# A change to a kernel

A Trainium2 kernel in Tile for eight cores. Each change is traced through the code before it is run; then its result is given, and at the end why.

## The inputs

From the reference program:

~~~python
D_MODEL = 1024
BATCH = 1
SEQ = 1024
DEPTH = 1
GRID_W = 64
CTX_LEN = 256
RET_HEADS = 4
RET_DK = 128
RET_DV = 128
RET_CHUNK = 128
GLA_HEADS = 4
GLA_DK = 64
GLA_DV = 128
GLA_RANK = 16
GLA_TAU = 16.0
GLA_CHUNK = 64
RET_WIDTH = RET_HEADS * RET_DV
GLA_WIDTH = GLA_HEADS * GLA_DV
D_MIX = RET_WIDTH + GLA_WIDTH
D_FF = 2816
N_MOD = 9
ROPE_BASE = 10000.0
EPS = 1e-6
IN_WIDTHS = (RET_HEADS * RET_DK, RET_HEADS * RET_DK, RET_WIDTH, RET_WIDTH,
             GLA_HEADS * GLA_DK, GLA_HEADS * GLA_DK, GLA_WIDTH, GLA_WIDTH, GLA_RANK, GLA_RANK)
IN_COLS = sum(IN_WIDTHS)
IN_SPLITS = tuple(int(v) for v in np.cumsum(IN_WIDTHS)[:-1])
kernel_name = "hybrid_retention_gla_macaron_dit"
~~~

The reference program's inputs, by name, type and shape, before any split over the cores:

~~~text
x: bfloat16 [1, 1024, 1024]
c: bfloat16 [1, 1024]
ctx: bfloat16 [1, 256, 1024]
c_ctx: bfloat16 [1024]
ada_w: bfloat16 [1, 1024, 9216]
ada_b: bfloat16 [1, 9216]
norm1_w: bfloat16 [1, 1024]
ffn1_w1: bfloat16 [1, 1024, 2816]
ffn1_w3: bfloat16 [1, 1024, 2816]
ffn1_w2: bfloat16 [1, 2816, 1024]
norm2_w: bfloat16 [1, 1024]
w_in: bfloat16 [1, 1024, 3616]
ret_decay_f: bfloat16 [1, 4]
ret_decay_b: bfloat16 [1, 4]
ret_norm_w: bfloat16 [1, 512]
gla_gate_w_f: bfloat16 [1, 16, 256]
gla_gate_b_f: bfloat16 [1, 256]
gla_gate_w_b: bfloat16 [1, 16, 256]
gla_gate_b_b: bfloat16 [1, 256]
gla_norm_w: bfloat16 [1, 512]
w_out: bfloat16 [1, 1024, 1024]
norm3_w: bfloat16 [1, 1024]
ffn2_w1: bfloat16 [1, 1024, 2816]
ffn2_w3: bfloat16 [1, 1024, 2816]
ffn2_w2: bfloat16 [1, 2816, 1024]
final_norm_w: bfloat16 [1024]
~~~

## The kernel

This version passes the check below. Parts that the changes do not touch are left out, as marked.

~~~python
import numpy as np
import ml_dtypes
import concourse.bass as bass
from concourse import mybir
from concourse.libnrt import PhysicalAddress, get_dma_mask_from_physical, logical_to_physical_core_id
BF = mybir.dt.bfloat16
F32 = mybir.dt.float32
ACTF = mybir.ActivationFunctionType
OP = mybir.AluOpType
POOL = mybir.EngineType.Pool
ACT = mybir.EngineType.Activation
PE = mybir.EngineType.PE
DVE = mybir.EngineType.DVE
GROUPS = [list(range(8))]
EPS = 1e-6
NF = 11
CHUNKS = [(0, 2), (2, 2), (4, 2), (6, 2), (8, 3)]
CLAMP = 43.0
SYNC = mybir.DependencyInfo(mybir.DependencyClass.Sync, mybir.DependencyReason.DATA)
_SHARE = [
    ("krt", "qrt"),
    ("eR", "scG"),
# ... lines 23 to 39 left out
TAGS = {n: g[0] for g in _SHARE for n in g}
def input_shard_spec():
    return {
        "ffn1_w1": (None, None, "hbm"),
        "ffn1_w3": (None, None, "hbm"),
        "ffn1_w2": (None, "hbm", None),
        "ffn2_w1": (None, None, "hbm"),
        "ffn2_w3": (None, None, "hbm"),
        "ffn2_w2": (None, "hbm", None),
    }
def _consts():
# ... lines 51 to 76 left out
    c["rb"] = (t < i) / 16.0
    c["m1"] = np.where(tb == ib, t <= i, True) * 1.0
    j64 = np.arange(64)[None, :]
    c["m2"] = ((t % 64) >= j64) * 1.0
# ... lines 81 to 95 left out
    f["col"] = np.concatenate([127 - t, t, 31 - t % 32, t % 32, (t < 64) * 0.125, (t >= 64) * 0.125, np.tile(np.concatenate([np.arange(8) * 32, np.arange(8) * 128]), (128, 1))], axis=1)
# ... lines 97 to 103 left out
    n = np.arange(1024)
    fr = 10000.0 ** (-np.arange(32, dtype=np.float64) / 32)
    ar = (n // 64)[:, None] * fr
    ac = (n % 64)[:, None] * fr
    rope = np.concatenate(
        [np.cos(ar), np.cos(ar), np.cos(ac), np.cos(ac), -np.sin(ar), np.sin(ar), -np.sin(ac), np.sin(ac)], axis=1
    ).astype(ml_dtypes.bfloat16)
    return cb, off, cf, foff, rope
def _phys(arm, r):
    l0 = arm.logical % 128 - arm.logical % 8
    return PhysicalAddress.from_phys(logical_to_physical_core_id(l0 + r, arm.node_id_4 & 1, trn_type="TRN2"))
def kernel(tc, ins, outs):
# ... lines 116 to 125 left out
    with contextlib.ExitStack() as es:
# ... lines 127 to 130 left out
        def T(shape, dt, name, pool=None, **kw):
            return (pool or cur[0]).tile(shape, dt, name=name, tag=TAGS.get(name, name), **kw)
        def PS(shape, dt=F32, tag="mm", bufs=4):
            return ps.tile(shape, dt, name=tag, tag=tag, bufs=bufs)
# ... lines 135 to 144 left out
        cc = es.enter_context(
            tc.collective(
                replica_groups=GROUPS,
                shared_outs=[x[:] for x in (mrec1, mrec2, yrec, crec, arec, srec, hrec, zrec, full)],
                sems=14,
            )
        )
        S_M1, S_M2, S_Y, S_C, S_A, S_S, S_H, *S_X = cc.sems
        S_Z, S_F = S_X[0:2], S_X[2:6]
        def bcast(dst, src, sem, between=None, **pat):
            inc = cc.remote_dma_broadcast_einops(dst[:], src[:], remote_sem=sem, **pat)
            if between is not None:
                between()
            cc.wait_inc(sem, inc, acquire=[dst[:]])
        def preload(name):
            nc.scalar.preload_act_table_set(name)
        LNEXP = "natural_log_exp_and_others"
        SILU = "silu_and_others"
        def pair(dst, src, sem):
            for arm in tc.SwitchCoreId([POOL], n=128):
                ph = arm.pa.phys
                pa = PhysicalAddress.from_phys(ph ^ 1)
                cc.remote_dma(
                    dst[:], src[:], remote_sem=sem, pid=pa.pnc, routing_id=pa.rid,
                    dma_engine_mask=get_dma_mask_from_physical(ph, ph ^ 1),
                )
            cc.wait_inc(sem, 16, acquire=[dst[:]])
        cb = T([128, cb_np.shape[1]], BF, "cbt")
        cf = T([128, cf_np.shape[1]], F32, "cft")
        def CB(k, a=0, b=None):
            o, n = OFF[k]
            return cb[:, o + a : o + (n if b is None else b)]
        def CF(k, a=0, b=None):
            o, n = FOFF[k]
            return cf[:, o + a : o + (n if b is None else b)]
# ... lines 180 to 187 left out
        def bulk(dst, src, depth=4):
            i = nc.sync.dma_start(out=dst, in_=src)
            if len(chain) >= depth:
                tc.add_manual_dep(i.ins, chain[-depth].ins.name, SYNC, reason="bounded prefetch")
            for g in gates:
                tc.add_manual_dep(i.ins, g.ins.name, SYNC, reason="exchange first")
            gates.clear()
            chain.append(i)
# ... lines 196 to 210 left out
        for lo, hi, nm in ((0, 72, "ada_b"), (72, 80, "norm1_w"), (80, 88, "norm2_w"), (88, 96, "norm3_w"), (96, 100, "ret_norm_w"), (100, 104, "gla_norm_w")):
            nc.gpsimd.dma_start(out=vp[lo:hi, :], in_=ins[nm][0].rearrange("(a b) -> a b", b=128))
        def load_w13(which):
            w1 = ins[which + "_w1"][0].rearrange("(k p) n -> p k n", p=128)
            w3 = ins[which + "_w3"][0].rearrange("(k p) n -> p k n", p=128)
            r = []
            for ci, (f0, fn) in enumerate(CHUNKS):
                t1 = sb.tile([128, 8, fn * 128], BF, name=f"{which}w1_{ci}", tag=f"w1_{ci}")
                t3 = sb.tile([128, 8, fn * 128], BF, name=f"{which}w3_{ci}", tag=f"w3_{ci}")
                for kk in (0, 4):
                    dep = 4 if which == "ffn1" and len(chain) > 6 else 2
                    bulk(t1[:, kk : kk + 4, :], w1[:, kk : kk + 4, f0 * 128 : (f0 + fn) * 128], dep)
                    bulk(t3[:, kk : kk + 4, :], w3[:, kk : kk + 4, f0 * 128 : (f0 + fn) * 128], dep)
# ... lines 224 to 226 left out
        def load_w2(which):
            w2 = ins[which + "_w2"][0].rearrange("(k p) n -> p k n", p=128)
            if which == "ffn1":
                t = T([128, NF, 1024], BF, "ffn1w2")
            else:
                t = sb.tile([128, NF, 1024], BF, name="ffn2w2", tag="winC")
            for f in range(NF):
                bulk(t[:, f, :], w2[:, f, :])
            return t
# ... lines 236 to 240 left out
        for kk in range(0, 8, 2):
            i = nc.sync.dma_start(out=ada28[:, kk : kk + 2, 0:896], in_=ada[:, kk : kk + 2, bass.ds(pid * 896 + 2048, 896)])
            tc.add_manual_dep(i.ins, chain[-4].ins.name, SYNC, reason="bounded prefetch")
# ... lines 244 to 249 left out
        winB = sb.tile([128, 8, 1024], BF, name="winB")
        winC = sb.tile([128, 8, 1568], BF, name="winC", tag="winC")
        wind = ins["w_in"][0].rearrange("(k p) n -> p k n", p=128)
        def load_win():
            for k in range(8):
                bulk(winC[:, k, :], wind[:, k, 2048:3616])
            for h in range(2):
                for k in range(0, 8, 2):
                    bulk(winA[:, h, k : k + 2, :], wind[:, k : k + 2, 512 + 512 * h : 1024 + 512 * h])
            for k in range(0, 8, 2):
                bulk(winB[:, k : k + 2, 0:512], wind[:, k : k + 2, 0:512])
            for k in range(0, 8, 2):
                bulk(winB[:, k : k + 2, 512:1024], wind[:, k : k + 2, 1536:2048])
        load_win()
        def WIN(k, a, b):
            if a >= 2048:
                return winC[:, k, a - 2048 : b - 2048]
            if a >= 1536:
                return winB[:, k, a - 1024 : b - 1024]
            if a >= 512:
                return winA[:, (a - 512) // 512, k, (a - 512) % 512 : (b - 513) % 512 + 1]
            return winB[:, k, a:b]
        epst = T([128, 1], F32, "epst", pool=sb)
        nc.vector.memset(epst[:], EPS)
        def rstd_of(dst, src, n, parts=128):
            nc.scalar.activation(dst, src, ACTF.Ln, bias=epst[0:parts, :], scale=1.0 / n)
            nc.scalar.activation(dst, dst, ACTF.Exp, scale=-0.5)
        es.enter_context(tc.manual_schedule(engines={ACT, PE, DVE, POOL}))
        preload(LNEXP)
        def warm(n, tag="st", bufs=1):
            p = PS([128, 512], tag=tag, bufs=bufs)
            for _ in range(n):
                nc.tensor.matmul(p[:], ident, ident.unsqueeze(1).to_broadcast([128, 4, 128]), start=True, stop=True)
        tpc = PS([128, 16], BF, tag="tp", bufs=2)
        nc.tensor.transpose(tpc[:], vpc[0:16, :], ident[0:16, 0:16])
        cex = T([128, 16], F32, "cex", pool=sb)
        cond = T([128, 16], BF, "cond", pool=sb)
        nc.scalar.activation(cex[:], tpc[:], ACTF.Exp, scale=-1.0)
        nc.vector.tensor_scalar(cex[:], cex[:], 1.0, None, OP.add)
        nc.vector.reciprocal(cex[:], cex[:])
        nc.vector.tensor_tensor(cond[:], cex[:], tpc[:], OP.mult)
        condv = cond[:].rearrange("p (c k) -> p k c", c=2)
        def gemv(w, n, name):
            pm = PS([128, 2 * n])
            for a in range(n):
                for k in range(8):
                    nc.tensor.matmul(pm[:, 2 * a : 2 * a + 2], w[:, k, 128 * a : 128 * a + 128], condv[:, k, :], start=k == 0, stop=k == 7)
            t = T([128, 2 * n], F32, name)
            nc.vector.tensor_copy(t[:], pm[:])
            return t
        warm(2)
        msnd1 = gemv(ada01, 2, "msnd1")
        inc1 = cc.remote_dma_broadcast_einops(mrec1[:], msnd1[:], remote_sem=S_M1, repeat="R p f -> S p R f")
        nc.gpsimd.dma_start(out=cf[:], in_=cf_d[:, :])
        nc.gpsimd.dma_start(out=cb[:, 128:], in_=cb_d[:, 128:])
        nc.gpsimd.dma_start(out=rawb[:, 0:4], in_=ins["ret_decay_f"][0].partition_broadcast(128))
        nc.gpsimd.dma_start(out=rawb[:, 4:8], in_=ins["ret_decay_b"][0].partition_broadcast(128))
        nc.gpsimd.dma_start(out=gw[0:16, 0:256], in_=ins["gla_gate_w_f"][0])
        nc.gpsimd.dma_start(out=gw[16:32, 256:512], in_=ins["gla_gate_w_b"][0])
        nc.gpsimd.dma_start(out=gw[32:33, 0:256], in_=ins["gla_gate_b_f"][:, :])
        nc.gpsimd.dma_start(out=gw[32:33, 256:512], in_=ins["gla_gate_b_b"][:, :])
        aT = T([128, NF, 320], BF, "aT")
        ss3 = T([128, 3], F32, "ss3")
# ... lines 313 to 320 left out
        nc.vector.bn_aggr(mv1[:], st6[:])
        nc.vector.scalar_tensor_tensor(ss3[:, 2:3], mv1[:, 0:1], mv1[:, 0:1], mv1[:, 1:2], OP.mult, OP.add)
        nc.vector.tensor_scalar(ss3[:, 2:3], ss3[:, 2:3], 1024.0, None, OP.mult)
        rstd_of(ss3[:], ss3[:], 1024)
        preload(SILU)
        xT = T([128, 8, 160], BF, "xT", pool=sb)
# ... lines 327 to 344 left out
        def bc2(v, n):
            return v.unsqueeze(2).to_broadcast([128, n, 2])
# ... lines 347 to 356 left out
        cc.wait_inc(S_M1, inc1, acquire=[mrec1[:]])
        mod1 = T([128, 16, 2], F32, "mod1")
        nc.vector.tensor_tensor(mod1[:], mrec1[:].rearrange("p r (j c) -> p (r j) c", c=2), bc2(vec[:, 0:16], 16), OP.add)
        A1 = T([128, 8, 2], F32, "A1")
        nc.vector.scalar_tensor_tensor(A1[:], mod1[:, 8:16, :], 1.0, bc2(n1, 8), OP.add, OP.mult)
        hT = T([128, 8, 320], BF, "hT")
        for d in range(8):
            src = hps[d].rearrange("p (a b) -> p a b", a=2)
            dst = hT[:, d, :].rearrange("p (a b) -> p a b", a=2)
            for c, (lo, hi) in enumerate(((0, 128), (128, 160))):
                if d in (0, 2, 4):
                    nc.scalar.activation(
                        dst[:, :, lo:hi], src[:, :, lo:hi], ACTF.Identity, bias=mod1[:, d, c : c + 1], scale=A1[:, d, c : c + 1]
                    )
                else:
                    nc.vector.tensor_scalar(
                        dst[:, :, lo:hi], src[:, :, lo:hi], A1[:, d, c : c + 1], mod1[:, d, c : c + 1], OP.mult, OP.add
                    )
        lg = T([128, 10], F32, "lg", pool=sb)
# ... lines 376 to 383 left out
        CPOW = [None, 0, 1, 2, 6, 3, 4, 5]
        def gdc(a, k):
            return ident if k == 0 else gd[:, a, CPOW[k], :]
        def gdl(a, k):
            return ident if k == 0 else gd[:, a, 5 + k, :]
        def tables1():
            preload(LNEXP)
            lga = T([128, 10], F32, "lga", pool=sb)
            nc.vector.scalar_tensor_tensor(lga[:], rawb[:], -1.0, rawb[:], OP.mult, OP.max)
            nc.scalar.activation(lga[:], lga[:], ACTF.Exp, scale=-1.0)
            nc.scalar.activation(lga[:], lga[:], ACTF.Ln, bias=1.0)
            nc.vector.scalar_tensor_tensor(lg[:], rawb[:], 0.0, lga[:], OP.min, OP.subtract)
            csel = T([128, 8], F32, "csel", pool=sb)
            nc.vector.tensor_tensor(csel[:, 0:4], lg[:, 0:4], CF("sel"), OP.mult)
            nc.vector.tensor_tensor(csel[:, 4:8], lg[:, 4:8], CF("sel"), OP.mult)
            csum = T([128, 2], F32, "csum", pool=sb)
            nc.vector.reduce_sum(csum[:], csel[:].rearrange("p (a b) -> p a b", a=2), axis=mybir.AxisListType.X)
            for a in range(2):
                nc.vector.tensor_scalar(lgt[:, a, :], CF("col", 6, 22), lg[:, 8 + a : 9 + a], None, OP.mult)
            nc.scalar.activation(pw[:], lgt[:], ACTF.Exp)
            nc.scalar.activation(kdec[:, 0:4], lg[:, 0:4], ACTF.Exp, scale=CF("col", 0, 1))
            nc.scalar.activation(kdec[:, 4:8], lg[:, 4:8], ACTF.Exp, scale=CF("col", 1, 2))
            nc.scalar.activation(cdec[:, 0:1], csum[:, 0:1], ACTF.Exp, scale=CF("col", 2, 3))
            nc.scalar.activation(cdec[:, 1:2], csum[:, 1:2], ACTF.Exp, scale=CF("col", 3, 4))
            preload(SILU)
        def tables2():
# ... lines 410 to 414 left out
            for h in range(4):
                e1 = wk.tile([128, 128], F32, name="e1", tag="e1")
                nc.vector.tensor_scalar(e1[:], CB("dm"), lg[:, 4 + h : 5 + h], None, OP.mult)
                nc.vector.scalar_tensor_tensor(e1[:], CB("dp"), lg[:, h : h + 1], e1[:], OP.mult, OP.add)
                nc.scalar.activation(maskR[:, h, :], e1[:], ACTF.Exp)
                nc.scalar.activation(qdf[:, h, :], CB("i1"), ACTF.Exp, scale=lg[:, h : h + 1])
                nc.scalar.activation(qdb[:, h, :], CB("i1"), ACTF.Exp, scale=nlg[:, h : h + 1], bias=l129[:, h : h + 1])
            preload(SILU)
        def tables3(a):
            if a == 0:
                nc.vector.tensor_tensor(maskR[:], maskR[:], ident.unsqueeze(1).to_broadcast([128, 4, 128]), OP.add)
            if True:
                for k in range(13):
                    col = (1, 2, 3, 5, 6, 7, 9, 10, 11, 12, 13, 14, 15)[k]
                    nc.vector.tensor_scalar(gd[:, a, k, :], ident, pw[:, a, col : col + 1], None, OP.mult)
        def ffn_up(w13, f, rhs, dst, n):
            w1, w3, o = w13[f]
            p1 = PS([128, n])
            p3 = PS([128, n])
            for k in range(8):
                nc.tensor.matmul(p1[:], w1[:, k, o : o + 128], rhs[:, k, :], start=k == 0, stop=k == 7)
            for k in range(8):
                nc.tensor.matmul(p3[:], w3[:, k, o : o + 128], rhs[:, k, :], start=k == 0, stop=k == 7)
            nc.scalar.activation(dst[:, f, :], p1[:], ACTF.Silu)
            nc.vector.tensor_tensor(dst[:, f, :], dst[:, f, :], p3[:], OP.mult)
# ... lines 440 to 456 left out
        cc.wait_inc(S_M2, inc2, acquire=[mrec2[:]])
        pair(yrec, ysnd, S_Y)
        mod2 = T([128, 56, 2], F32, "mod2", pool=sb)
        nc.vector.tensor_tensor(mod2[:], mrec2[:].rearrange("p r (j c) -> p (r j) c", c=2), bc2(vec[:, 16:72], 56), OP.add)
        D1 = T([128, 8, 2], F32, "D1", pool=sb)
        nc.vector.tensor_scalar(D1[:], mod2[:, 0:8, :], 0.5, None, OP.mult)
        A2 = T([128, 8, 2], F32, "A2", pool=sb)
        nc.vector.scalar_tensor_tensor(A2[:], mod2[:, 16:24, :], 1.0, bc2(n2, 8), OP.add, OP.mult)
        A3 = T([128, 8, 2], F32, "A3", pool=sb)
        nc.vector.scalar_tensor_tensor(A3[:], mod2[:, 40:48, :], 1.0, bc2(n3, 8), OP.add, OP.mult)
        M8 = T([128, 8, 2], F32, "M8", pool=sb)
        nc.vector.tensor_scalar(M8[:], mod2[:, 48:56, :], 0.5, None, OP.mult)
# ... lines 469 to 472 left out
        def spread_m8():
            for g in range(2):
                pm = PS([128, 4, 128], tag="tp", bufs=2)
                for q in range(4):
                    nc.tensor.matmul(pm[:, q, :], CB("ones"), dgs[:, 4 * g + q, :], start=True, stop=True)
                nc.scalar.activation(m8b[:, 512 * g : 512 * g + 512], pm[:].rearrange("p a b -> p (a b)"), ACTF.Copy)
        x1T = T([128, 8, 160], F32, "x1T", pool=sb)
# ... lines 480 to 483 left out
        def down_fin(d):
            pp = pps[d]
            nc.tensor.matmul(pp[:], ident, yrec[:, d, :], start=False, stop=True)
            nc.vector.scalar_tensor_tensor(x1T[:, d, 0:128], pp[:, 0:128], D1[:, d, 0:1], xT[:, d, 0:128], OP.mult, OP.add)
            nc.vector.scalar_tensor_tensor(x1T[:, d, 128:160], pp[:, 128:160], D1[:, d, 1:2], xT[:, d, 128:160], OP.mult, OP.add)
            sq = wk.tile([128, 160], BF, name="sq", tag="sq", bufs=3)
            nc.scalar.activation(sq[:], x1T[:, d, :], ACTF.Square)
            sqs[d] = sq
        def down_mod(d):
            nc.vector.tensor_scalar(h2T[:, d, 0:128], x1T[:, d, 0:128], A2[:, d, 0:1], None, OP.mult)
            nc.vector.tensor_scalar(h2T[:, d, 128:160], x1T[:, d, 128:160], A2[:, d, 1:2], None, OP.mult)
        def stat(d):
            nc.tensor.matmul(pst[:], CB("ones"), sqs[d][:], start=d == 0, stop=d == 7)
# ... lines 497 to 523 left out
        rs2 = T([128, 160], F32, "rs2")
        rstd_of(rs2[:], pst[:], 1024)
        for g in range(2):
            hv = h2T[:, 4 * g : 4 * g + 4, :]
            nc.vector.tensor_tensor(hv, hv, rs2[:].unsqueeze(1).to_broadcast([128, 4, 160]), OP.mult)
            for d in range(4 * g, 4 * g + 4):
                if g == 0:
                    nc.scalar.activation(h2T[:, d, 0:128], h2T[:, d, 0:128], ACTF.Identity, bias=mod2[:, 8 + d, 0:1])
                else:
                    nc.vector.tensor_scalar(h2T[:, d, 0:128], h2T[:, d, 0:128], mod2[:, 8 + d, 0:1], None, OP.add)
            cv_ = h2T[:, 4 * g : 4 * g + 4, 128:160]
            nc.vector.tensor_tensor(cv_, cv_, mod2[:, 8 + 4 * g : 12 + 4 * g, 1:2].to_broadcast([128, 4, 32]), OP.add)
        def proj(c0, n=512):
            p = PS([128, n])
            for k in range(8):
                nc.tensor.matmul(p[:], h2T[:, k, 0:128], WIN(k, c0, c0 + n), start=k == 0, stop=k == 7)
            return p
        def ls_act(z, a):
            nc.scalar.activation(a, z, ACTF.Abs)
            nc.scalar.activation(a, a, ACTF.Exp, scale=-1.0)
            nc.scalar.activation(a, a, ACTF.Ln, bias=1.0)
        pg = PS([32, 160])
        for k in range(8):
            nc.tensor.matmul(pg[:], WIN(k, 3584, 3616), h2T[:, k, :], start=k == 0, stop=k == 7)
        p89 = T([33, 160], BF, "p89")
        nc.gpsimd.memset(p89[32:33, :], 1.0)
        nc.vector.tensor_copy(p89[0:32, :], pg[:])
        pc = PS([128, 448])
# ... lines 552 to 560 left out
        for j in range(4):
            nc.tensor.matmul(
                pz[32 * j : 32 * j + 32, :], p89[:, 128:160],
                gw[:].rearrange("p (a b) -> p a b", a=2)[:, :, 64 * j : 64 * j + 64], start=True, stop=True,
                tile_position=(0, 32 * j),
            )
        gc = T([128, 128], BF, "gc")
        lsc = wk.tile([128, 128], F32, name="lsc", tag="e1")
# ... lines 569 to 577 left out
        pzl = PS([128, 512])
        nc.tensor.matmul(pzl[:], p89[:, 0:128], gw[:], start=True, stop=True)
        lsa = T([128, 512], F32, "lsa")
        ls_act(pzl[:], lsa[:])
# ... lines 582 to 586 left out
        for a in range(2):
            nc.gpsimd.tensor_copy(gcd[:, :, a, :], gc[:].rearrange("p (a b) -> p a b", a=2))
        pcr = PS([128, 136], tag="tp", bufs=2)
        nc.tensor.matmul(pcr[:, 0:64], CB("crf"), gc[:, 0:64], start=True, stop=True)
        nc.tensor.matmul(pcr[:, 64:128], CB("crb"), gc[:, 64:128], start=True, stop=True)
        for a in range(2):
            nc.tensor.matmul(pcr[:, 128 + 4 * a : 132 + 4 * a], gcd[:, a, :, :], CB("cind"), start=True, stop=True)
        cer = T([128, 128], F32, "cer")
        nc.scalar.activation(cer[:], pcr[:, 0:128], ACTF.Exp)
# ... lines 596 to 605 left out
        def pack_decay(dec, snd):
            hi = snd[:, :, 192:194].rearrange("p (g s) c -> p g s c", g=2)
            lo = snd[:, :, 194:196].rearrange("p (g s) c -> p g s c", g=2)
            src = dec[:].unsqueeze(2).to_broadcast([128, 2, 4, 2])
            nc.vector.tensor_copy(hi, src)
            nc.vector.tensor_tensor(lo, src, hi, OP.subtract)
        def rope_of(q0, nm):
            r = T([128, 512], BF, nm)
            t = T([128, 512], BF, nm + "t")
            C = rope[:, 0:128].unsqueeze(1).to_broadcast([128, 4, 128])
# ... lines 616 to 619 left out
            for b in range(2):
                S = sv[:, :, b, :].unsqueeze(1).to_broadcast([128, 4, 2, 32])
                nc.vector.tensor_tensor(tv[:, :, :, b, :], qv[:, :, :, 1 - b, :], S, OP.mult)
            nc.vector.tensor_tensor(r[:], r[:], t[:], OP.add)
            return r
        pk = proj(512)
# ... lines 626 to 634 left out
        def decays(a, g):
            pb = PS([128, 384], tag="tp", bufs=2)
            nc.tensor.matmul(
                pb[:], gl[:, 256 * a + 128 * g : 256 * a + 128 * g + 128], CB("wf" if a == 0 else "wb"), start=True, stop=True
            )
            cl = wk.tile([128, 128], F32, name="clampt", tag="e1")
# ... lines 641 to 643 left out
            nc.scalar.activation(edp[:, a, g, :], cl[:], ACTF.Exp)
            nc.scalar.activation(edm[:, a, g, :], cl[:], ACTF.Exp, scale=-1.0)
            col = 127 if a == 0 else 0
            nc.vector.tensor_copy(ad32[:, g, a : a + 1], efu[:, a, g, col : col + 1])
# ... lines 648 to 659 left out
        for j in range(4):
# ... lines 661 to 663 left out
            p = j % 2
            nc.tensor.matmul(pa_[:, 0:256], ck[rows, :], cv[rows, :], start=True, stop=True, tile_position=(32 * j, 0))
            for a in range(2):
                nc.tensor.matmul(
                    pa_[64 * p : 64 * p + 64, 256 + 128 * a : 384 + 128 * a], ckg[rows, a, :], cgv[rows, :],
                    start=True, stop=True, tile_position=(32 * j, 64 * p),
                )
            g = j // 2
# ... lines 672 to 685 left out
        pR = PS([128, 512])
        nc.tensor.matmul(pR[:, 0:256], CB("rf"), gl[:, 0:256], start=True, stop=True)
        nc.tensor.matmul(pR[:, 256:512], CB("rb"), gl[:, 256:512], start=True, stop=True)
        eR = T([128, 512], BF, "eR")
        nc.scalar.activation(eR[:], pR[:], ACTF.Exp)
# ... lines 691 to 708 left out
        for h in range(4):
            g, p = h // 2, h % 2
            for a in range(2):
                nc.tensor.matmul(
                    stG[64 * p : 64 * p + 64, g, a, :], kh[:, 256 * a + 64 * h : 256 * a + 64 * h + 64],
                    gv[:, 128 * h : 128 * h + 128], start=True, stop=True,
                )
        vfb = T([128, 4, 2, 128], BF, "vfb")
        for h in range(4):
            nc.scalar.activation(vfb[:, h, 1, :], pv2[:, 128 * h : 128 * h + 128], ACTF.Copy, scale=kdec[:, 4 + h : 5 + h])
            nc.vector.tensor_scalar(vfb[:, h, 0, :], pv2[:, 128 * h : 128 * h + 128], kdec[:, h : h + 1], None, OP.mult)
        for g in range(2):
# ... lines 721 to 724 left out
        for hh in range(2):
            stA = PS([128, 2, 2, 128])
            for q in range(2):
                h = 2 * hh + q
                nc.tensor.matmul(stA[:, q, :, :], kr[:, 128 * h : 128 * h + 128], vfb[:, h, :, :], start=True, stop=True)
            for q in range(2):
                h = 2 * hh + q
# ... lines 732 to 737 left out
        cc.wait_inc(S_C, incc, acquire=[crec[:]])
# ... lines 739 to 741 left out
        for a in range(2):
            qs = slice(64, 128) if a == 0 else slice(0, 64)
            ks = slice(0, 64) if a == 0 else slice(64, 128)
            for p in range(2):
                nc.gpsimd.tensor_tensor(qx[a][:, :, p, :], qTm[:, :, p, qs], exx[:, a, :, qs], OP.mult)
            nc.gpsimd.tensor_tensor(kx[a][:], kTg[:, :, ks], exx[:, a, :, ks], OP.mult)
        for a in range(2):
            for p in range(2):
                nc.gpsimd.tensor_tensor(qin[a][:, :, p, :], qTm[:, :, p, :], efu[:, a, :, :], OP.mult)
        ob = T([128, 8, 192], BF, "ob")
        cdr = T([128, 8, 2], F32, "cdr")
# ... lines 753 to 755 left out
        GLA = [(128, 160, 0), (160, 192, 1)]
        nc.vector.tensor_tensor(cdr[:], crec[:, :, 192:194], crec[:, :, 194:196], OP.add)
        for n_ in range(7):
            for lo, hi, a in GLA:
# ... lines 760 to 762 left out
                dst = ob[:, 0 if a == 0 else 7, lo:hi] if n_ == 6 else cv2
                nc.vector.scalar_tensor_tensor(dst, prev, cdr[:, c, a : a + 1], crec[:, c, lo:hi], OP.mult, OP.add)
        tpk = PS([128, 4, 128], BF, tag="tp", bufs=2)
        for h in range(4):
# ... lines 767 to 776 left out
        qr0 = T([128, 512], BF, "qr0")
        nc.scalar.activation(qr0[:], pq[:], ACTF.Copy, scale=128.0 ** -0.5)
        qr = rope_of(qr0, "qr")
        P1 = PS([128, 4, 128])
        P2 = PS([128, 4, 64])
        for h in range(4):
            g, p = h // 2, h % 2
            for b in range(2):
                bs = slice(64 * b, 64 * b + 64)
                nc.tensor.matmul(P1[bs, h, bs], kd[0][:, g, bs], qd[0][:, g, p, bs], start=True, stop=True)
                nc.tensor.matmul(P2[bs, h, :], kd[1][:, g, bs], qd[1][:, g, p, bs], start=True, stop=True)
            nc.tensor.matmul(P1[0:64, h, 64:128], kx[0][:, g, :], qx[0][:, g, p, :], start=True, stop=True)
            nc.tensor.matmul(P1[64:128, h, 0:64], kx[1][:, g, :], qx[1][:, g, p, :], start=True, stop=True)
        cc.wait_inc(S_A, inca, acquire=[arec[:]])
        nc.vector.tensor_tensor(adr[:], arec[:, :, 192:194], arec[:, :, 194:196], OP.add)
        for n_ in range(7):
            for lo, hi, a in GLA:
                c = n_ if a == 0 else 7 - n_
                nx = c + 1 if a == 0 else c - 1
                nc.vector.scalar_tensor_tensor(ob[:, nx, lo:hi], ob[:, c, lo:hi], adr[:, c, a : a + 1], arec[:, c, lo:hi], OP.mult, OP.add)
        for a in range(2):
            po = PS([128, 8, 64])
            av = arec[:, :, 64 * a : 64 * a + 64]
            for k in range(8):
                c = k if a == 0 else 7 - k
                nc.tensor.matmul(po[:, c, :], gdl(a, k), s0[:, a, :], start=k == 0, stop=False)
            for k in range(7):
                if a == 0:
                    o, r = po[:, k + 1 : 8, :], av[:, 0 : 7 - k, :]
                else:
                    o, r = po[:, 0 : 7 - k, :], av[:, k + 1 : 8, :]
                nc.tensor.matmul(o, gdl(a, k), r, start=False, stop=k == 6)
            nc.scalar.activation(ob[:, :, 64 * a : 64 * a + 64], po[:], ACTF.Copy)
        incs = cc.remote_dma_broadcast_einops(srec[:], ob[:], remote_sem=S_S, rearrange="R p S f -> S p R f")
        tpq = PS([128, 4, 128], BF, tag="tp", bufs=2)
        for h in range(4):
            nc.tensor.transpose(tpq[:, h, :], qr[:, 128 * h : 128 * h + 128], ident)
        qT = T([128, 4, 128], BF, "qT")
        nc.scalar.activation(qT[:], tpq[:], ACTF.Copy)
        preload(SILU)
        pgr = proj(1536)
        sgr = T([128, 512], BF, "sgr")
        nc.scalar.activation(sgr[:], pgr[:], ACTF.Silu)
        psc = PS([128, 4, 128])
        for h in range(4):
            nc.tensor.matmul(psc[:, h, :], kT[:, h, :], qT[:, h, :], start=True, stop=True)
        scR = T([128, 4, 128], BF, "scR")
        scG = T([128, 4, 128], BF, "scG")
        sc2 = T([128, 4, 64], BF, "sc2")
        nc.vector.tensor_tensor(scG[:], P1[:], CB("m1").unsqueeze(1).to_broadcast([128, 4, 128]), OP.mult)
        nc.vector.tensor_tensor(sc2[:], P2[:], CB("m2").unsqueeze(1).to_broadcast([128, 4, 64]), OP.mult)
        for b in range(2):
            bs = slice(64 * b, 64 * b + 64)
            nc.vector.tensor_tensor(scG[bs, :, bs], scG[bs, :, bs], sc2[bs, :, :], OP.add)
        qTf = T([128, 4, 128], BF, "qTf")
        qTb = T([128, 4, 128], BF, "qTb")
        nc.vector.tensor_tensor(qTf[:], qT[:], qdf[:], OP.mult)
        nc.vector.tensor_tensor(qTb[:], qT[:], qdb[:], OP.mult)
        nc.vector.tensor_tensor(scR[:], psc[:], maskR[:], OP.mult)
        pgg = proj(3072)
        sgg = T([128, 512], BF, "sgg")
        nc.scalar.activation(sgg[:], pgg[:], ACTF.Silu)
        preload(LNEXP)
        oR = PS([128, 4, 128], tag="oR", bufs=1)
        oG = PS([128, 4, 128], tag="st", bufs=1)
        for h in range(4):
            nc.tensor.matmul(oG[:, h, :], scG[:, h, :], gv[:, 128 * h : 128 * h + 128], start=h == 0, stop=False)
        for h in range(4):
            nc.tensor.matmul(oR[:, h, :], scR[:, h, :], vr[:, 128 * h : 128 * h + 128], start=h == 0, stop=False)
        cc.wait_inc(S_S, incs, acquire=[srec[:]])
        for h in range(4):
            g, p = h // 2, h % 2
            nc.tensor.matmul(oG[:, h, :], qin[0][:, g, p, :], srec[:, 4 * g : 4 * g + 4, 128:160], start=False, stop=False)
            nc.tensor.matmul(oG[:, h, :], qin[1][:, g, p, :], srec[:, 4 * g : 4 * g + 4, 160:192], start=False, stop=h == 3)
        for h in range(4):
            nc.tensor.matmul(oR[:, h, :], qTf[:, h, :], srec[:, 2 * h : 2 * h + 2, 0:64], start=False, stop=False)
            nc.tensor.matmul(oR[:, h, :], qTb[:, h, :], srec[:, 2 * h : 2 * h + 2, 64:128], start=False, stop=h == 3)
        omix = T([128, 8, 128], BF, "omix")
        mv = T([128, 4, 2], F32, "mv")
        st4 = T([128, 4, 6], F32, "st4")
        for h in range(4):
            nc.vector.bn_stats(st4[:, h, :], oR[:, h, :])
        for h in range(4):
            nc.vector.bn_aggr(mv[:, h, :], st4[:, h, :])
        l8 = T([128, 8], F32, "l8")
        gss = T([128, 4], F32, "gss")
        for h in range(4):
            j = wk.tile([128, 128], BF, name="gjunk", tag="sq", bufs=3)
            nc.scalar.activation(j[:], oG[:, h, :], ACTF.Square, accum_out=gss[:, h : h + 1])
        nc.scalar.activation(l8[:, 4:8], gss[:], ACTF.Ln, bias=epst[:], scale=1.0 / 128)
        nc.scalar.activation(l8[:, 0:4], mv[:, :, 1], ACTF.Ln, bias=epst[:])
        nc.scalar.activation(l8[:], l8[:], ACTF.Exp, scale=-0.5)
        nmr = T([128, 4], F32, "nmr")
        nc.vector.scalar_tensor_tensor(nmr[:], mv[:, :, 0], -1.0, l8[:, 0:4], OP.mult, OP.mult)
        orn = T([128, 4, 128], BF, "orn")
        for h in range(4):
            nc.scalar.activation(orn[:, h, :], oR[:, h, :], ACTF.Identity, bias=nmr[:, h : h + 1], scale=l8[:, h : h + 1])
        for h in range(4):
            nc.vector.scalar_tensor_tensor(omix[:, 4 + h, :], oG[:, h, :], l8[:, 4 + h : 5 + h], sgg[:, 128 * h : 128 * h + 128], OP.mult, OP.mult)
        for g in range(2):
            nc.vector.tensor_tensor(
                omix[:, 2 * g : 2 * g + 2, :], orn[:, 2 * g : 2 * g + 2, :],
                sgr[:, 256 * g : 256 * g + 256].rearrange("p (a b) -> p a b", a=2), OP.mult,
            )
        oT = T([128, 8, 128], BF, "oT")
        for g in (1, 0):
            tp = PS([128, 4, 128], BF, tag="tp", bufs=2)
            for q in range(4):
                nc.tensor.transpose(tp[:, q, :], omix[:, 4 * g + q, :], ident)
            for q in range(4):
                c = 4 * g + q
                if q % 2:
                    nc.scalar.activation(oT[:, c, :], tp[:, q, :], ACTF.Copy, scale=nmix[:, c : c + 1])
                else:
                    nc.vector.tensor_scalar(oT[:, c, :], tp[:, q, :], nmix[:, c : c + 1], None, OP.mult)
        x2T = T([128, 8, 128], F32, "x2T", pool=sb)
        h3T = T([128, 8, 128], BF, "h3T", pool=sb)
        pst3 = PS([128, 128], tag="st", bufs=1)
        sq3 = {}
        x2s = []
        def stat3(d):
            nc.tensor.matmul(pst3[:], CB("ones"), sq3[d][:], start=d == 0, stop=d == 7)
        for d in range(8):
            pp = PS([128, 128])
            for n_, c in enumerate((4, 5, 6, 7, 0, 1, 2, 3)):
                nc.tensor.matmul(pp[:], wout[:, c, d * 128 : d * 128 + 128], oT[:, c, :], start=n_ == 0, stop=n_ == 7)
            nc.vector.scalar_tensor_tensor(x2T[:, d, :], pp[:], mod2[:, 24 + d, 0:1], x1T[:, d, 0:128], OP.mult, OP.add)
            sq = wk.tile([128, 128], BF, name="sq3", tag="sq", bufs=3)
            nc.scalar.activation(sq[:], x2T[:, d, :], ACTF.Square)
            sq3[d] = sq
            nc.vector.tensor_scalar(h3T[:, d, :], x2T[:, d, :], A3[:, d, 0:1], None, OP.mult)
            if d >= 2:
                stat3(d - 2)
        stat3(6)
        stat3(7)
        x2 = T([128, 2, 512], BF, "x2", pool=sb)
        def back_a(w):
            nc.vector.tensor_copy(x2Tb[:, w, :, :], x2T[:, :, 64 * w : 64 * w + 64])
        def back_b(w):
            tp = PS([128, 4, 128], BF, tag="tp", bufs=2)
            for d in range(8):
                rows = slice(64 * (d // 4), 64 * (d // 4) + 64)
                nc.tensor.transpose(tp[rows, d % 4, :], x2Tb[:, w, d, :], ident)
            nc.scalar.activation(x2[:, w, :], tp[:].rearrange("p a b -> p (a b)"), ACTF.Copy)
        warm(9, "oR")
        rs3 = T([128, 128], F32, "rs3", pool=sb)
        rstd_of(rs3[:], pst3[:], 1024)
        for g in range(2):
            hv = h3T[:, 4 * g : 4 * g + 4, :]
            nc.vector.tensor_tensor(hv, hv, rs3[:].unsqueeze(1).to_broadcast([128, 4, 128]), OP.mult)
            for d in range(4 * g, 4 * g + 4):
                if g == 0:
                    nc.scalar.activation(h3T[:, d, :], h3T[:, d, :], ACTF.Identity, bias=mod2[:, 32 + d, 0:1])
                else:
                    nc.vector.tensor_scalar(h3T[:, d, :], h3T[:, d, :], mod2[:, 32 + d, 0:1], None, OP.add)
        pair(hrec, h3T, S_H)
        preload(SILU)
        mixs.close()
        cur[0] = es.enter_context(tc.sbuf_pool(name="fin", bufs=1))
        x2Tb = T([128, 2, 8, 64], BF, "x2Tb")
        fw = T([128, 512], BF, "fw")
        for h in range(2):
            nc.sync.dma_start(out=fw[64 * h : 64 * h + 64, :], in_=ins["final_norm_w"][512 * h : 512 * h + 512].partition_broadcast(64))
        two = T([128, 2, 64], F32, "two")
        a2o = T([128, NF, 2, 64], BF, "a2o")
        a2p = T([128, NF, 2, 64], BF, "a2p")
        def scale_w2(f):
            nc.vector.tensor_tensor(w2b[:, f, :], w2b[:, f, :], m8b[:], OP.mult)
        def up2(h3, act, w, f):
            w1, w3, o = w13b[f]
            p1 = PS([128, 64])
            p3 = PS([128, 64])
            for k in range(8):
                nc.tensor.matmul(p1[:], w1[:, k, o : o + 128], h3[:, k, 64 * w : 64 * w + 64], start=k == 0, stop=k == 7)
            for k in range(8):
                nc.tensor.matmul(p3[:], w3[:, k, o : o + 128], h3[:, k, 64 * w : 64 * w + 64], start=k == 0, stop=k == 7)
            nc.scalar.activation(act[:, f, w, :], p1[:], ACTF.Silu)
            nc.vector.tensor_tensor(act[:, f, w, :], act[:, f, w, :], p3[:], OP.mult)
        nc.vector.tensor_tensor(
            two[:], ident[:, 0:64].unsqueeze(1).to_broadcast([128, 2, 64]), ident[:, 64:128].unsqueeze(1).to_broadcast([128, 2, 64]), OP.add
        )
        zsnd = T([128, 2, 512], BF, "zsnd")
        def down2(pp, act, w, f, start, stop):
            for h in range(2):
                nc.tensor.matmul(
                    pp[64 * h : 64 * h + 64, :], act[:, f, w, :], w2b[:, f, 512 * h : 512 * h + 512],
                    start=start, stop=stop, tile_position=(0, 64 * h),
                )
        fss = T([128, 2], F32, "fss")
        fr = T([128, 2], F32, "fr")
        osb = T([128, 2, 512], BF, "osb")
        ot = T([128, 256], BF, "ot")
        fjunk = T([128, 512], BF, "fjunk")
        x3 = [PS([128, 512], tag="oR", bufs=1), PS([128, 512], tag="st", bufs=1)]
        pfs = [PS([128, 1], tag="tp", bufs=2), PS([128, 1], tag="tp", bufs=2)]
        ov = out[0].rearrange("(r w p) (h f) -> w h p r f", w=2, p=64, h=2)
        NS = (1, 2)
        x3a = T([128, 512], F32, "x3a")
        xs = [x3a, x3[1]]
        def scale_a():
            for h in range(2):
                rows = slice(64 * h, 64 * h + 64)
                nc.vector.tensor_tensor(x3a[rows, :], x3[0][rows, :], m8b[rows, 512 * h : 512 * h + 512], OP.mult)
        def square(w):
            nc.scalar.activation(fjunk[:], xs[w][:], ACTF.Square, accum_out=fss[:, w : w + 1])
        def finish_wave(w):
            nc.tensor.matmul(pfs[w][:], two[:].rearrange("p a b -> p (a b)"), fss[:, w : w + 1], start=True, stop=True)
            f_ = fr[:, w : w + 1]
            rstd_of(f_, pfs[w][:], 1024)
            nc.scalar.activation(ot[:], xs[w][:, 256:512], ACTF.Copy, scale=f_)
            nc.vector.scalar_tensor_tensor(osb[:, w, 0:256], xs[w][:, 0:256], f_, fw[:, 0:256], OP.mult, OP.mult)
            nc.vector.tensor_tensor(osb[:, w, 256:512], ot[:], fw[:, 256:512], OP.mult)
            n = 512 // NS[w]
            incf = []
            for i in range(NS[w]):
                cs = slice(n * i, n * i + n)
                incf.append(cc.remote_dma_broadcast_einops(full[:, w, :, cs], osb[:, w, cs], remote_sem=S_F[w + i], repeat="R p f -> S p R f"))
            for i in range(NS[w]):
                cs = slice(n * i, n * i + n)
                cc.wait_inc(S_F[w + i], incf[i], acquire=[full[:, w, :, cs]])
                for h in range(2):
                    nc.sync.dma_start(out=ov[w, h, :, :, cs], in_=full[64 * h : 64 * h + 64, w, :, cs])
        for w in range(2):
            for f in range(NF):
                up2(h3T, a2o, w, f)
                if w == 1:
                    if f == 1:
                        scale_a()
                    if f in (3, 5):
                        back_b(f // 2 - 1)
            for f in range(NF):
                up2(hrec, a2p, w, f)
                if w == 0 and f in (5, 7):
                    back_a(f // 2 - 2)
                if w == 1:
                    if f == 2:
                        nc.vector.tensor_tensor(x3a[:], x3a[:], x2[:, 0, :], OP.add)
                        square(0)
                    scale_w2(f)
            if w == 1:
                preload(LNEXP)
                finish_wave(0)
            pp = PS([128, 512])
            for f in range(NF):
                down2(pp, a2p, w, f, f == 0, f == NF - 1)
            nc.scalar.activation(zsnd[:, w, 0:256], pp[:, 0:256], ACTF.Copy)
            nc.vector.tensor_copy(zsnd[:, w, 256:512], pp[:, 256:512])
            pair(zrec[:, w, :], zsnd[:, w, :], S_Z[w])
            if w == 1:
                nc.tensor.matmul(x3[w][:], ident, x2[:, w, :], start=True, stop=False)
            for f in range(NF):
                down2(x3[w], a2o, w, f, w == 0 and f == 0, False)
            nc.tensor.matmul(x3[w][:], ident, zrec[:, w, :], start=False, stop=True)
            if w == 1:
                square(1)
        finish_wave(1)
~~~

## The check

Each version is built for the chip and then run in the instruction-level simulator with its race detector on. The run must end, and the outputs must be finite and agree with the reference within bounds. A version can fail by a data race, a semaphore race, a deadlock, NaN or inf, wrong values, a read of memory that it has not written, or a refusal by the build. The simulator fills memory that was never written with NaN and refuses most reads of bytes that still belong to an earlier tile. Tile gives a tile its slot at its first write; tiles of one tag take their slots in the order in which the code first writes them, while other ready work may be reordered; a deadlock over slots is found when the kernel is built.

## Change 1, to the kernel above

~~~diff
--- before.py
+++ after.py
@@ -979,18 +979,34 @@
                 nc.vector.tensor_tensor(x3a[rows, :], x3[0][rows, :], m8b[rows, 512 * h : 512 * h + 512], OP.mult)
         def square(w):
             nc.scalar.activation(fjunk[:], xs[w][:], ACTF.Square, accum_out=fss[:, w : w + 1])
+        def fsum(w):
+            nc.tensor.matmul(pfs[w][:], two[:].rearrange("p a b -> p (a b)"), fss[:, w : w + 1], start=True, stop=True)
+        I32 = mybir.dt.int32
+        nt = T([128, 2], F32, "nt")
+        def rsqrt_pool(m):
+            y, t = nt[:, 0:1], nt[:, 1:2]
+            nc.gpsimd.tensor_scalar(y.bitcast(I32), m.bitcast(I32), 1, None, OP.logical_shift_right)
+            nc.gpsimd.tensor_scalar(y.bitcast(I32), y.bitcast(I32), -1, 0x5F3759DF, OP.mult, OP.add)
+            for _ in range(3):
+                nc.gpsimd.tensor_tensor(t, y, y, OP.mult)
+                nc.gpsimd.tensor_tensor(t, t, m, OP.mult)
+                nc.gpsimd.tensor_scalar(t, t, -0.5, 1.5, OP.mult, OP.add)
+                nc.gpsimd.tensor_tensor(y, y, t, OP.mult)
+            nc.gpsimd.tensor_copy(m, y)
+        incw = {}
         def finish_wave(w):
-            nc.tensor.matmul(pfs[w][:], two[:].rearrange("p a b -> p (a b)"), fss[:, w : w + 1], start=True, stop=True)
             f_ = fr[:, w : w + 1]
-            rstd_of(f_, pfs[w][:], 1024)
             nc.scalar.activation(ot[:], xs[w][:, 256:512], ACTF.Copy, scale=f_)
             nc.vector.scalar_tensor_tensor(osb[:, w, 0:256], xs[w][:, 0:256], f_, fw[:, 0:256], OP.mult, OP.mult)
             nc.vector.tensor_tensor(osb[:, w, 256:512], ot[:], fw[:, 256:512], OP.mult)
             n = 512 // NS[w]
-            incf = []
+            incf = incw[w] = []
             for i in range(NS[w]):
                 cs = slice(n * i, n * i + n)
                 incf.append(cc.remote_dma_broadcast_einops(full[:, w, :, cs], osb[:, w, cs], remote_sem=S_F[w + i], repeat="R p f -> S p R f"))
+        def store_wave(w):
+            n = 512 // NS[w]
+            incf = incw[w]
             for i in range(NS[w]):
                 cs = slice(n * i, n * i + n)
                 cc.wait_inc(S_F[w + i], incf[i], acquire=[full[:, w, :, cs]])
@@ -1004,18 +1020,26 @@
                         scale_a()
                     if f in (3, 5):
                         back_b(f // 2 - 1)
+                    if f >= 2 and f % 2 == 0:
+                        scale_w2(f // 2 - 1)
             for f in range(NF):
                 up2(hrec, a2p, w, f)
                 if w == 0 and f in (5, 7):
                     back_a(f // 2 - 2)
                 if w == 1:
-                    if f == 2:
+                    if f == 0:
                         nc.vector.tensor_tensor(x3a[:], x3a[:], x2[:, 0, :], OP.add)
                         square(0)
-                    scale_w2(f)
+                    if f == 2:
+                        fsum(0)
+                        nc.scalar.activation(fr[:, 0:1], pfs[0][:], ACTF.Identity, bias=epst[:], scale=1.0 / 1024)
+                        rsqrt_pool(fr[:, 0:1])
+                    if f == 10:
+                        finish_wave(0)
+                    if f % 2 == 0:
+                        scale_w2(5 + f // 2)
             if w == 1:
                 preload(LNEXP)
-                finish_wave(0)
             pp = PS([128, 512])
             for f in range(NF):
                 down2(pp, a2p, w, f, f == 0, f == NF - 1)
@@ -1023,10 +1047,15 @@
             nc.vector.tensor_copy(zsnd[:, w, 256:512], pp[:, 256:512])
             pair(zrec[:, w, :], zsnd[:, w, :], S_Z[w])
             if w == 1:
+                store_wave(0)
+            if w == 1:
                 nc.tensor.matmul(x3[w][:], ident, x2[:, w, :], start=True, stop=False)
             for f in range(NF):
                 down2(x3[w], a2o, w, f, w == 0 and f == 0, False)
             nc.tensor.matmul(x3[w][:], ident, zrec[:, w, :], start=False, stop=True)
             if w == 1:
                 square(1)
+        fsum(1)
+        rstd_of(fr[:, 1:2], pfs[1][:], 1024)
         finish_wave(1)
+        store_wave(1)
~~~

### Trace

1. Hunks in the diff's order:
   - Hunk 1 moves the `pfs` matmul into `fsum(w)` and adds tile `nt` [128,2] F32 in the `fin` pool. It adds `rsqrt_pool(m)`, fifteen gpsimd instructions on `nt` and on `m`, which is a column of `fr`. `finish_wave` keeps the scaling and the sends, and `store_wave` takes the `S_F` waits and the output DMAs.
   - Hunk 2, wave 1: `scale_w2` is spread over both loops. The `x3a` add and `square(0)` move to f == 0. `fsum(0)`, an Identity activation into `fr[:, 0:1]` and `rsqrt_pool` run at f == 2. `finish_wave(0)` runs at f == 10. The tags touched are `tp` and `mm`.
   - Hunk 3 puts `store_wave(0)` after the wave-1 `pair`. The tail is `fsum(1)`, `rstd_of` on `fr[:, 1:2]`, `finish_wave(1)`, `store_wave(1)`.

2. Does `scale_w2` still cover each f once? The first loop uses f = 2, 4, 6, 8, 10 with `f // 2 - 1` = 0, 1, 2, 3, 4. The second uses f = 0, 2, ..., 10 with `5 + f // 2` = 5, 6, ..., 10. That is eleven indices with no repeat, and NF is 11.

3. Can a scaled row reach a product that must be unscaled? Wave 0's `down2(pp, a2p, 0, ...)` and `down2(x3[0], a2o, 0, ...)` read unscaled `w2b`, and `scale_a` applies `m8b` afterwards. The first scaling is now at f == 2 of wave 1's first loop, after all wave-0 `down2` calls in program order. The in-place `nc.vector.tensor_tensor(w2b[:, f, :], ...)` is a write after read on tracked tiles, so DVE waits for those matmuls. Wave 1's `down2` calls follow both loops, so all eleven rows are scaled by then. The value is right on both waves.

4. Is `x3a` complete before `square(0)`? `scale_a()` at f == 1 writes both row halves from `x3[0]`, whose last matmul `ident, zrec[:, 0, :]` is in wave 0. `back_b(0)` runs at f == 3 (3 // 2 - 1 = 0) and writes `x2[:, 0, :]`; `back_b(1)` runs at f == 5. The add `x3a + x2[:, 0, :]` now comes at f == 0 of the next loop, after all of these. `square(0)` then writes `fjunk` and `fss[:, 0:1]`. The earlier position therefore has every input written under its name.

5. Do the `tp` slots (bufs=2) come in a safe order? First writes of that tag in the tail are `back_b(0)`, `back_b(1)`, `fsum(0)`, `fsum(1)`. The two `pfs` tiles are created early but first written in `fsum`. Each `back_b` tile is freed by its ACT copy into `x2`. `pfs[0]` is freed by the Identity activation. `fsum(1)` therefore always finds a slot, and no `tp` tile is first written between the two `fsum` calls. No slot cycle appears here.

6. Could PE and ACT wait on each other around `fsum(0)`? On PE, `fsum(0)` follows the matmuls of `up2(hrec, a2p, 1, 2)`. It needs `fss[:, 0:1]` from `square(0)`, which ACT runs after the Silu of f = 0. That needs DVE's add, which follows DVE's product of f = 0. All of these depend only on PE work of f = 0 or earlier. The `mm` tag has four slots, two per `up2`: f = 2 needs the slots of f = 0, freed by its Silu and product. The chain moves forward only.

7. ACT neighbours at f == 2: the Identity follows Silu of f = 2 and reads PSUM `pfs[0]` [128,1] with `bias=epst[:]` and `scale=1.0 / 1024`, giving mean square plus EPS. Does Identity need a table switch? Identity, Copy and Square are cheap filler functions, and Trainium's ScalarE page states that such functions appear in every set; the SILU set stays valid. `finish_wave(0)` uses only Copy on ACT. `preload(LNEXP)` still precedes the only later Ln and Exp, in `rstd_of(fr[:, 1:2], ...)`, with no Silu after it.

8. Are the Pool operands legal? `m` is `fr[:, 0:1]` and `y`, `t` are columns of `nt`, all SBUF, so the ban on PSUM from Pool is kept: the PSUM read is done by ACT first. Shapes are all [128,1] and 4-byte aligned, and the bitcast is between 4-byte types. Each operand starts at partition 0. Whether the builder accepts `logical_shift_right` on int32 from Pool is not stated by the Trainium skill, so this stays a residual risk, not a finding.

9. Does the integer step give a usable guess if done in fp32? Take m = 1.0: bits 0x3F800000, shifted 0x1FC00000 = 532676608. Then -532676608 + 1597463007 = 1064786399, near 0x3F7759DF, about 0.966. The GPSIMD page of the Trainium skill says the ordinary elementwise path computes in fp32, so large integers round, here by some tens of units. One unit is one last mantissa bit of y, so the guess moves by roughly 1e-5 relative. The result is positive and below 2^31, so conversion to int32 does not overflow.

10. Newton by hand from 0.966: t = 0.933, times m = 0.933, t = -0.4666 + 1.5 = 1.0334, y = 0.9983. The second trip gives about 0.999996, the third about 1. The errors shrink well below bf16 output precision. The initial error of the method is a few percent for any positive m, so three trips suffice, and m is at least EPS.

11. Are the Pool steps ordered? Consecutive Pool instructions are no barrier between Q7 cores, but each step here reads the same partitions it writes, and Tile tracks `nt` and `fr`. First access to `y` is a write; `t` is written by `y * y` before its first read. `nc.gpsimd.tensor_copy(m, y)` closes the loop after the last read of `m`. The ACT and DVE reads of `f_` in `finish_wave(0)` at f == 10 depend on that copy through `fr`.

12. Can Pool's in-order stream stall? Its order is: wave-0 `pair`, fifteen rsqrt steps, the broadcast of `full[:, 0]`, wave-1 `pair`, the waits, and later the two broadcasts of wave 1. The broadcast needs `osb[:, 0, :]`, written by ACT and DVE work at f == 10 which needs no later Pool work. Every core sends its broadcast before its wave-1 `pair`, and sends each before waiting for it. No cross-core cycle forms.

13. Do semaphores mix after the split? Wave 0 uses `S_F[0]`, wave 1 uses `S_F[1]` and `S_F[2]`, and the pairs use `S_Z[0]`, `S_Z[1]`. `incw[0]` has one entry, `incw[1]` two. The `wait_inc` with `acquire=[full[:, w, :, cs]]` still stands directly before the DMAs that read `full`, so the moved wait goes with its reads. The separated send and wait has the shape already used for `S_M1`.

14. Reuse: `ot` is rewritten in `finish_wave(1)` after wave 0's DVE read, a tracked edge. `osb` and `full` are split by `w`. `nt` adds eight bytes of data per partition before padding; growth is small. Lines 23 to 39 hide the tags, so a shared tag for `nt` cannot be examined.

15. Weighing: the riskiest new access is the Pool arithmetic on `nt` and `fr[:, 0:1]`, closed by `nc.gpsimd.tensor_copy(m, y)` ahead of the reads at f == 10 and by the tolerance of the guess to fp32 rounding. No certain fault was met. The open point is the build's view of an int32 shift on Pool, a refusal if it occurs. The forecast is that the version passes.

Verdict before the run: it passes the check (chance of passing: 66 in 100).

### Result

The version was refused by the build.

~~~text
AssertionError: tensor_scalar on nc.gpsimd: op0=logical_shift_right and op1=bypass must each be one of bypass, add, subtract, mult, max, min, is_equal, is_gt, is_ge, is_le, is_lt, the Pool engine's TENSOR_SCALAR op set (neuron-cc: NCC_IXCG966 "Instruction engine check failed (Pool)"; a bit-vector op pair is a Vector-engine-only form there, NCC_IBIR766). not_equal and the bit-vector ops run on nc.vector.tensor_scalar; divide, pow, mod and abs_max on neither engine's tensor_scalar
~~~

## Trying a fix

The message names `tensor_scalar on nc.gpsimd` with `op0=logical_shift_right` and `op1=bypass`, and says that a bit-vector op is a Vector-engine form. The line is the first of `rsqrt_pool`, which change 1 added: it shifts `m.bitcast(I32)` right by 1 on Pool. Steps 8 and 15 of the trace left exactly this open as a risk; neither found it. A repair that keeps this integer guess has to halve the bit pattern with a legal engine and op. The message points to `nc.vector.tensor_scalar`, and both `nt` and `fr` lie in SBUF, so only the engine of this line has to change. Replacing the shift by a multiplication with 0.5 would rest on how Pool treats a fractional immediate with integers. The other fourteen Pool instructions use only `mult`, `add`, products and a copy, so none repeats the slip.

~~~diff
--- before.py
+++ after.py
@@ -986,5 +986,5 @@
         def rsqrt_pool(m):
             y, t = nt[:, 0:1], nt[:, 1:2]
-            nc.gpsimd.tensor_scalar(y.bitcast(I32), m.bitcast(I32), 1, None, OP.logical_shift_right)
+            nc.vector.tensor_scalar(y.bitcast(I32), m.bitcast(I32), 1, None, OP.logical_shift_right)
             nc.gpsimd.tensor_scalar(y.bitcast(I32), y.bitcast(I32), -1, 0x5F3759DF, OP.mult, OP.add)
             for _ in range(3):
~~~

The shift now stands on the engine that the message allows, with integer tiles and an integer immediate. Tile tracks `fr` and `nt`, so DVE waits for the Identity activation and Pool waits for DVE. DVE's new wait depends only on PE and ACT work through f = 2, so no cycle arises, and no tile is added. The remaining risk is the int32 `mult` and `add` on Pool with 0x5F3759DF, or a later fault that the refusal hid. Chance of passing: 80 in 100.

The patched version passed the check.

The run confirms that the refusal is gone and that the integer `mult` and `add` on Pool passes; it was not made on a chip. The patch cures the fault for the check and gives up one thing: one of the fifteen steps leaves Pool for DVE. The forecast's "only on PE and ACT work through f = 2" is false: `square(0)` also waits for DVE's own earlier add into `x3a`.

## Why change 1 failed

The rule that decides the case comes from the message: Pool's `tensor_scalar` has an op set of its own, and both of its ops must be in it. The Trainium skill's page on DVE scalar operands and raw-bit mode describes exact logical shifts for the Vector engine.

Before the change, `rstd_of` made this factor on ACT with `Ln` and `Exp`, so no bit-vector op was needed there.

On a chip. The build refuses this version, so no program exists and nothing reaches a chip.

The trace in hindsight. Step 8 went wrong. Its operand checks hold, but it tested memory, shape, alignment and start partition and left the opcode open: "this stays a residual risk, not a finding". Step 15 named the same "int32 shift on Pool" and still forecast a pass. The printed diff gave the sign: `OP.logical_shift_right` is the only bit-vector op in `rsqrt_pool`.

Step 12 is false in one point: it counts "the waits" in Pool's in-order stream. By default `cc.wait_inc` executes nothing and holds no engine; later accesses to the `acquire=` buffer wait. Its finding of no cycle stands.

The arithmetic of steps 9 and 10 recounts correctly, and step 9 rightly allows for fp32 rounding in the `OP.mult, OP.add` line. The run of the patched version showed no second fault.

To carry over. When a change puts elementwise arithmetic on Pool, check each opcode of each `tensor_scalar` against Pool's own op set, apart from memory and dtype; a bit-vector op such as `logical_shift_right` belongs on `nc.vector`.
